# A change to a kernel

A Trainium2 kernel in Tile for eight cores. Each change is traced through the code before it is run; then its result is given, and at the end why.

## The inputs

From the reference program:

~~~python
D_MODEL = 1024
BATCH = 1
SEQ = 512
DEPTH = 2
EPS = 1e-6
D_FF = 2816
RET_HEADS = 4
RET_DK = 128
RET_DV = 256
RET_QK = RET_HEADS * RET_DK
RET_V = RET_HEADS * RET_DV
RET_CHUNK = 128
ROPE_BASE = 10000.0
DIL_CONFIGS = ((128, 1), (512, 4), (2048, 16))
DIL_HEADS_PER_GROUP = 4
DIL_HEADS = DIL_HEADS_PER_GROUP * len(DIL_CONFIGS)
DIL_DH = 128
DIL_WIDTH = DIL_HEADS * DIL_DH
DIL_OUT = DIL_HEADS_PER_GROUP * DIL_DH
N_BUCKETS = 32
MAX_DISTANCE = 1024
NEG = -1e30
IN_SIZES = (RET_QK, RET_QK, RET_V, RET_V, DIL_WIDTH, DIL_WIDTH, DIL_WIDTH, D_MODEL, D_MODEL)
IN_WIDTH = sum(IN_SIZES)
IN_SPLITS = tuple(int(s) for s in np.cumsum(IN_SIZES)[:-1])
kernel_name = "hybrid_retention_dilated_macaron_encoder"
_drawn_inputs = setup_float32
def setup_float32(seed: int = 0) -> dict:
    key = jax.random.key(0)
    ks = jax.random.split(key, 24)
    f32 = jnp.float32
    nrm = lambda k, shape, fan_in: jax.random.normal(k, shape, f32) * (fan_in ** -0.5)
    gain = lambda k, shape: 1.0 + 0.02 * jax.random.normal(k, shape, f32)
    decay_exp = (5.0 + jnp.arange(RET_HEADS, dtype=f32))[None, None, :] + \
        0.25 * jax.random.uniform(ks[9], (DEPTH, 2, RET_HEADS), f32)
    return {
        "x": jax.random.normal(ks[0], (BATCH, SEQ, D_MODEL), f32),
        "rel_bias": 0.2 * jax.random.normal(ks[1], (N_BUCKETS, DIL_HEADS), f32),
        "norm_ffn1": gain(ks[2], (DEPTH, D_MODEL)),
        "ffn1_gate": nrm(ks[3], (DEPTH, D_MODEL, D_FF), D_MODEL),
        "ffn1_up": nrm(ks[4], (DEPTH, D_MODEL, D_FF), D_MODEL),
        "ffn1_down": nrm(ks[5], (DEPTH, D_FF, D_MODEL), D_FF),
        "norm_mix": gain(ks[6], (DEPTH, D_MODEL)),
        "w_in": nrm(ks[7], (DEPTH, D_MODEL, IN_WIDTH), D_MODEL),
        "b_gate": 0.02 * jax.random.normal(ks[8], (DEPTH, 2 * D_MODEL), f32),
        "ret_decay_exp": decay_exp,
        "ret_norm": gain(ks[10], (DEPTH, RET_V)),
        "w_ret_o": nrm(ks[11], (DEPTH, RET_V, D_MODEL), RET_V),
        "dil_q_norm": gain(ks[12], (DEPTH, DIL_DH)),
        "dil_k_norm": gain(ks[13], (DEPTH, DIL_DH)),
        "w_dil_o": nrm(ks[14], (DEPTH, DIL_OUT, D_MODEL), DIL_OUT),
        "w_out": nrm(ks[15], (DEPTH, D_MODEL, D_MODEL), D_MODEL),
        "norm_ffn2": gain(ks[16], (DEPTH, D_MODEL)),
        "ffn2_gate": nrm(ks[17], (DEPTH, D_MODEL, D_FF), D_MODEL),
        "ffn2_up": nrm(ks[18], (DEPTH, D_MODEL, D_FF), D_MODEL),
        "ffn2_down": nrm(ks[19], (DEPTH, D_FF, D_MODEL), D_FF),
    }
def setup_float32(seed=0):
    import zlib
    import numpy as np
    out = dict(_drawn_inputs(seed))
    spreads = {}
    factors = {'rel_bias': 3.463,
     'norm_ffn1': 3.932,
     'norm_mix': 2.862,
     'b_gate': 8.0,
     'ret_norm': 6.281,
     'dil_q_norm': 8.0,
     'dil_k_norm': 8.0,
     'norm_ffn2': 5.128}
    for name, (base, spread) in spreads.items():
        noise = np.random.default_rng([zlib.crc32(name.encode()), seed]).standard_normal(out[name].shape)
        drawn = base * np.exp(spread * noise) if base else spread * noise
        out[name] = __import__('jax').numpy.asarray(drawn.astype(out[name].dtype))
    for name, factor in factors.items():
        out[name] = (out[name] * factor).astype(out[name].dtype)
    return out
def setup_inputs():
    return {k: jnp.asarray(v).astype(jnp.bfloat16) for k, v in setup_float32(0).items()}
~~~

## The kernel

This version passes the check below.

~~~python
import math
import numpy as np
import ml_dtypes
import concourse.bass as bass
from concourse import mybir
BF = mybir.dt.bfloat16
HF = mybir.dt.float16
F32 = mybir.dt.float32
AF = mybir.ActivationFunctionType
OP = mybir.AluOpType
AX = mybir.AxisListType
PSUM = bass.MemoryType.PSUM
DRAM = bass.MemoryType.DRAM
GROUPS = [list(range(8))]
EPS = 1e-6
L = 2
FT = [(0, 128), (128, 128), (256, 96)]
CV0, CRV, CV12, CK0, CRK, CK1, CQ, CRQ, CRG, CGA, CGB = 0, 128, 384, 640, 768, 896, 1152, 1536, 1664, 1920, 2048
WMC = 2176
def input_shard_spec():
    ax = ("core_a", "core_b", "hbm")
    return {
        "ffn1_gate": (None, None, ax),
        "ffn1_up": (None, None, ax),
        "ffn1_down": (None, None, ax),
        "ffn2_gate": (None, None, ax),
        "ffn2_up": (None, None, ax),
        "ffn2_down": (None, None, ax),
        "w_ret_o": (None, None, ax),
        "w_dil_o": (None, None, ax),
        "w_out": (None, None, ax),
    }
def _t5_bucket(rel):
    nb, max_exact = 16, 8
    ret = np.where(rel > 0, nb, 0)
    n = np.abs(rel)
    nf = np.maximum(n, 1).astype(np.float32)
    large = max_exact + (np.log(nf / np.float32(max_exact)) / np.float32(math.log(1024 / max_exact)) * np.float32(nb - max_exact)).astype(np.int32)
    large = np.minimum(large, nb - 1)
    return ret + np.where(n < max_exact, n, large)
def _consts():
    bf = ml_dtypes.bfloat16
    n = np.arange(512)
    t = (n // 128) + 4 * (n % 128)
    hot = np.zeros((2, 35, 7 * 255), np.float32)
    m = np.arange(-127, 128)
    for j in range(2):
        for ph in range(7):
            s = (ph - 2 - j) if ph < 6 else 0
            d = s + 4 * m
            col = ph * 255 + np.arange(255)
            hot[j, _t5_bucket(d), col] = 1.0
            hot[j, 32, col] = np.where(np.abs(d) <= 64, 0.0, -1e30)
            hot[j, 33, col] = np.where((d % 4 == 0) & (np.abs(d) <= 256), 0.0, -1e30)
            hot[j, 34, col] = np.where(d % 16 == 0, 0.0, -1e30)
    inv = (10000.0 ** (-np.arange(64, dtype=np.float32) / 64)).astype(np.float32)
    ang = t[None, :].astype(np.float32) * inv[:, None]
    cs = np.stack([np.concatenate([np.cos(ang)] * 2, 0), np.concatenate([np.sin(ang)] * 2, 0)], 1).astype(np.float32)
    rot = np.zeros((128, 128), np.float32)
    for i in range(64):
        rot[i + 64, i] = -1.0
        rot[i, i + 64] = 1.0
    delta = np.zeros((2, 128, 4, 256), np.float32)
    for j in range(2):
        tq = np.concatenate([t[128 * j:128 * j + 128], t[256 + 128 * j:384 + 128 * j]])
        for kb in range(4):
            tk = t[128 * kb:128 * kb + 128]
            delta[j, :, kb, :] = tq[None, :] - tk[:, None]
    eye = np.eye(128, dtype=np.float32)
    return dict(hot=hot.astype(bf), cs=cs, rot=rot.astype(np.float16), delta=delta.reshape(2, 128, 1024), eye32=eye, eyeh=eye.astype(np.float16), eye=eye.astype(bf), flip=eye[::-1].astype(bf))
def kernel(tc, ins, outs):
    nc = tc.nc
    V, S, T, G, SP = nc.vector, nc.scalar, nc.tensor, nc.gpsimd, nc.sync
    E = mybir.EngineType
    S.preload_act_table_set("natural_log_exp_and_others")
    C = {k: nc.inline_tensor(v, name="c_" + k) for k, v in _consts().items()}
    spid = SP.snap(SP.partition_id())
    sh = nc.s_assert_within(SP.snap(spid >> 1), 0, 3, skip_runtime_bounds_check_because="rank is below 8")
    gpid = G.snap(G.partition_id())
    gh = nc.s_assert_within(G.snap(gpid >> 1), 0, 3, skip_runtime_bounds_check_because="rank is below 8")
    gj = G.snap(gpid & 1, min_val=0, max_val=1)
    vj = V.snap(V.partition_id() & 1, min_val=0, max_val=1)
    from contextlib import ExitStack
    with ExitStack() as es:
        def pool(name, bufs=1, space=None):
            kw = {} if space is None else {"space": space}
            return es.enter_context(tc.tile_pool(name=name, bufs=bufs, **kw))
        cp = pool("const")
        wp = pool("w")
        ap1 = pool("act1")
        ap2 = pool("act2", 2)
        ap3 = pool("act3", 3)
        dr = pool("dram", 1, DRAM)
        pm = pool("pm", 4, PSUM)
        pS = pool("pS", 1, PSUM)
        pt = pool("pt", 1, PSUM)
        def mm(name, shape=(128, 512)):
            return pm.tile(list(shape), F32, name=name, tag="mm")
        es.enter_context(tc.manual_schedule(engines={E.PE, E.Activation, E.DVE, E.SP}))
        xt = []
        xr = ins["x"][0].rearrange("(i r) d -> r i d", r=4)
        for r in range(4):
            a = ap1.tile([128, 1024], BF, name=f"xt{r}", tag=["rt1", "rt2", "PT", "K0V"][r])
            SP.dma_start(out=a[:], in_=xr[r])
            xt.append(a)
        g1a = cp.tile([128, 8], BF, name="g1a")
        S.dma_start(out=g1a[:], in_=ins["norm_ffn1"][0].rearrange("(k p) -> p k", p=128))
        eyeh = cp.tile([128, 128], HF, name="eyeh")
        S.dma_start(out=eyeh[:], in_=C["eyeh"][:, :])
        rbl = cp.tile([35, 3], BF, name="rbl")
        G.dma_start(out=rbl[:], in_=C["eye"][93:128, 125:128])
        hot = ap1.tile([35, 1785], BF, name="hot", tag="XO")
        G.dma_start(out=hot[:], in_=C["hot"][bass.ds(gj, 1), :, :].squeeze(0))
        G.dma_start(out=rbl[0:32, :], in_=ins["rel_bias"].rearrange("b (g h) -> b g h", h=4)[:, :, bass.ds(gh, 1)].squeeze(2))
        de = cp.tile([128, 4], BF, name="de")
        for l in range(L):
            for d in range(2):
                G.dma_start(out=de[:, 2 * l + d:2 * l + d + 1], in_=ins["ret_decay_exp"][l, d, bass.ds(gh, 1)].partition_broadcast(128))
        eye = cp.tile([128, 128], BF, name="eye")
        G.dma_start(out=eye[:], in_=C["eye"][:, :])
        flip = cp.tile([128, 128], BF, name="flip")
        G.dma_start(out=flip[:], in_=C["flip"][:, :])
        eye32 = cp.tile([128, 128], F32, name="eye32")
        G.dma_start(out=eye32[:], in_=C["eye32"][:, :])
        xc = ap1.tile([128, 4, 128], BF, name="xc", tag="Q")
        for r in range(4):
            G.dma_start(out=xc[:, r, :], in_=xr[r][:, bass.ds(gpid * 128, 128)])
        gn = cp.tile([128, 32], F32, name="gn")
        gnb = cp.tile([128, 32], BF, name="gnb")
        GC = {}
        V.memset(gnb[:], 0.0)
        def ld(key, src, n):
            c = ld.c
            for l in range(L):
                GC[key, l] = c + l * (n // L)
            G.dma_start(out=gnb[:, c:c + n], in_=src)
            ld.c += n
        ld.c = 0
        for nm in ("norm_mix", "norm_ffn2", "norm_ffn1"):
            ld(nm, ins[nm][:, bass.ds(gpid * 128, 128)].rearrange("l p -> p l"), 2)
        for nm in ("dil_q_norm", "dil_k_norm"):
            ld(nm, ins[nm].rearrange("l p -> p l"), 2)
        for l in range(L):
            GC["ret", l] = ld.c
            G.dma_start(out=gnb[:, ld.c:ld.c + 2], in_=ins["ret_norm"].rearrange("l (h d p) -> l h p d", h=4, d=2)[l, bass.ds(gh, 1)].squeeze(0))
            ld.c += 2
        for l in range(L):
            GC["b", l] = ld.c
            G.dma_start(out=gnb[:, ld.c:ld.c + 2], in_=ins["b_gate"].rearrange("l (d c p) -> l c p d", d=2, c=8)[l, bass.ds(gpid, 1)].squeeze(0))
            ld.c += 2
        dl = ap1.tile([128, 1024], F32, name="dl", tag="OAD")
        G.dma_start(out=dl[:], in_=C["delta"][bass.ds(gj, 1), :, :].squeeze(0))
        roth = cp.tile([128, 128], HF, name="rot")
        G.dma_start(out=roth[:], in_=C["rot"][:, :])
        cs = cp.tile([128, 2, 512], F32, name="cs")
        G.dma_start(out=cs[:], in_=C["cs"][:, :, :])
        cso = cp.tile([128, 2, 256], F32, name="cso")
        for qb in range(2):
            G.dma_start(out=cso[:, :, 128 * qb:128 * qb + 128], in_=C["cs"][:, :, bass.ds(gj * 128 + 256 * qb, 128)])
        def gcol(nm, l, d=0):
            c = GC[nm, l] + d
            return gn[:, c:c + 1]
        def load_ffn(l, w):
            wg = wp.tile([128, 8, 352], BF, name=f"wg{w}_{l}", tag=f"wg{w}")
            wu = wp.tile([128, 8, 352], BF, name=f"wu{w}_{l}", tag=f"wu{w}")
            wd = wp.tile([128, 8, 3, 128], BF, name=f"wd{w}_{l}", tag=f"wd{w}")
            gs = ins[f"ffn{w}_gate"][l].rearrange("(k p) f -> p k f", p=128)
            us = ins[f"ffn{w}_up"][l].rearrange("(k p) f -> p k f", p=128)
            n = 2 if (l, w) == (0, 1) else 4
            for h in range(0, 8, n):
                SP.dma_start(out=wg[:, h:h + n, :], in_=gs[:, h:h + n, :])
                SP.dma_start(out=wu[:, h:h + n, :], in_=us[:, h:h + n, :])
            ds = ins[f"ffn{w}_down"][l]
            ds = ds.rearrange("(r f) d -> f r d", r=8)
            for m, (o, n) in enumerate(FT):
                SP.dma_start(out=wd[0:n, :, m, :], in_=ds[o:o + n, :, :])
            return wg, wu, wd
        def load_mix(l):
            wm = wp.tile([128, 8, WMC], BF, name=f"wm_{l}", tag="wm")
            ws = ins["w_in"][l].rearrange("(k p) c -> p k c", p=128)
            def ld(dst, n, src):
                SP.dma_start(out=wm[:, :, dst:dst + n], in_=ws[:, :, bass.ds(src, n)])
            dq, dk, dv = 3072, 3072 + 1536, 3072 + 3072
            ld(CRK, 128, sh * 128 + 512)
            ld(CRV, 256, sh * 256 + 1024)
            ld(CV0, 128, sh * 128 + dv)
            ld(CK0, 128, sh * 128 + dk)
            ld(CRQ, 128, sh * 128)
            ld(CRG, 256, sh * 256 + 2048)
            for g in range(3):
                ld(CQ + 128 * g, 128, sh * 128 + dq + 512 * g)
            ld(CK1, 128, sh * 128 + dk + 512)
            ld(CK1 + 128, 128, sh * 128 + dk + 1024)
            ld(CV12, 128, sh * 128 + dv + 512)
            ld(CV12 + 128, 128, sh * 128 + dv + 1024)
            ld(CGA, 128, spid * 128 + 7680)
            ld(CGB, 128, spid * 128 + 8704)
            wro = wp.tile([128, 8, 128], BF, name=f"wro_{l}", tag="wro")
            SP.dma_start(out=wro[:], in_=ins["w_ret_o"][l].rearrange("(k p) c -> p k c", p=128))
            wdo = wp.tile([128, 4, 128], BF, name=f"wdo_{l}", tag="wdo")
            SP.dma_start(out=wdo[:], in_=ins["w_dil_o"][l].rearrange("(k p) c -> p k c", p=128))
            wo = wp.tile([128, 8, 128], BF, name=f"wo_{l}", tag="wo")
            SP.dma_start(out=wo[:], in_=ins["w_out"][l].rearrange("(k p) c -> p k c", p=128))
            return wm, wro, wdo, wo
        wf1 = load_ffn(0, 1)
        wmix = load_mix(0)
        wf2 = load_ffn(0, 2)
        epst = cp.tile([128, 1], F32, name="epst")
        V.memset(epst[:], EPS)
        onet = cp.tile([128, 1], F32, name="onet")
        V.memset(onet[:], 1.0)
        kst = cp.tile([128, 1], F32, name="kst")
        V.memset(kst[:], math.log(128 ** -0.5))
        o1 = cp.tile([128, 128], BF, name="o1")
        V.memset(o1[:], 1.0)
        of32 = cp.tile([128, 128], F32, name="of32")
        V.memset(of32[:], 1.0)
        STT = []
        for hf in range(2):
            a = cp.tile([128, 256], F32, name=f"ST{hf}")
            V.memset(a[:], 0.0)
            STT.append(a)
        o128 = cp.tile([128, 128], BF, name="o128")
        V.memset(o128[:], 1.0 / 128)
        o256 = cp.tile([128, 128], BF, name="o256")
        V.memset(o256[:], 1.0 / 256)
        g1f = cp.tile([128, 8], F32, name="g1f")
        V.tensor_copy(g1f[:], g1a[:])
        XN = ap2.tile([128, 2, 8, 256], HF, name="XN0", tag="XN")
        fb = ap1.tile([3, 1785], BF, name="fb", tag="HA00")
        gp = dr.tile([3, 1785], BF, name="gp")
        def bias_rows():
            for i in range(4):
                w = min(510, 1785 - 510 * i)
                pb = mm(f"pb{i}")
                T.matmul(pb[0:3, 0:w], lhsT=rbl[:], rhs=hot[:, 510 * i:510 * i + w], start=True, stop=True)
                V.tensor_copy(fb[:, 510 * i:510 * i + w], pb[0:3, 0:w])
            G.dma_start(out=gp[:], in_=fb[:])
        for r in range(4):
            junk = ap1.tile([128, 1024], BF, name="junk", tag="OAR")
            ss = ap2.tile([128, 1], F32, name="ss")
            S.activation(junk[:], xt[r][:], AF.Square, accum_out=ss[:])
            S.activation(ss[:], ss[:], AF.Ln, bias=epst[:], scale=1.0 / 1024)
            S.activation(ss[:], ss[:], AF.Exp, scale=-0.5)
            xh = ap2.tile([128, 1024], HF, name="xh", tag="pr")
            V.tensor_scalar(xh[:], xt[r][:], ss[:], None, OP.mult)
            for k4 in range(2):
                ptt = pt.tile([128, 4, 128], HF, name="ptx", tag="pt") if k4 else mm("ptx").bitcast(HF)[:, 0:512].rearrange("p (a b) -> p a b", a=4)
                for k in range(4):
                    kk = 4 * k4 + k
                    T.transpose(ptt[:, k, :], xh[:, 128 * kk:128 * kk + 128], eyeh[:])
                for k in range(4):
                    kk = 4 * k4 + k
                    dst = XN[:, r // 2, kk, (r % 2) * 128:(r % 2) * 128 + 128]
                    if k % 2:
                        V.tensor_scalar(dst, ptt[:, k, :], g1f[:, kk:kk + 1], None, OP.mult)
                    else:
                        S.activation(dst, ptt[:, k, :], AF.Copy, scale=g1f[:, kk:kk + 1])
        xres = cp.tile([128, 512], F32, name="xres")
        lg = cp.tile([128, 4], F32, name="lg")
        lgn = cp.tile([128, 4], F32, name="lgn")
        bt0 = cp.tile([128, 2, 512], BF, name="bt0")
        bt12 = cp.tile([128, 256], BF, name="bt12")
        DT = [cp.tile([128, 4, 256], BF, name=f"DT{l}") for l in range(L)]
        def setup_xres():
            ptt = pt.tile([128, 4, 128], BF, name="ptx", tag="pt")
            for r in range(4):
                T.transpose(ptt[:, r, :], xc[:, r, :], eye[:])
            V.tensor_copy(xres[:], ptt[:].rearrange("p a b -> p (a b)"))
        def setup_small():
            V.tensor_copy(gn[:], gnb[:])
            c0 = GC["dil_q_norm", 0]
            V.tensor_scalar(gn[:, c0:c0 + 2], gn[:, c0:c0 + 2], 128 ** -0.5, None, OP.mult)
            c0 = GC["b", 0]
            V.tensor_scalar(gn[:, c0:c0 + 4], gn[:, c0:c0 + 4], -1.0, None, OP.mult)
            S.activation(lg[:], de[:], AF.Exp, scale=-math.log(2.0))
            S.activation(lg[:], lg[:], AF.Ln, bias=onet[:], scale=-1.0)
            V.tensor_scalar(lgn[:], lg[:], -1.0, None, OP.mult)
        def setup_bias_tiles():
            gpa = gp[:]
            for qb in range(2):
                G.dma_start(out=bt0[:, qb, :].rearrange("p (a b) -> p a b", a=4),
                            in_=bass.AP(gpa.tensor, gpa.offset + (2 - 2 * qb) * 255, [[1, 128], [255, 4], [1, 128]]))
            for g in range(2):
                G.dma_start(out=bt12[:, 128 * g:128 * g + 128],
                            in_=bass.AP(gpa.tensor, gpa.offset + (1 + g) * 1785 + 6 * 255, [[1, 128], [1, 128]]))
        def setup_decay(l, c):
            t1 = ap1.tile([128, 512], F32, name="dt1", tag="eg")
            t2 = ap1.tile([128, 512], F32, name="dt2", tag="tm")
            dc = dl[:, 512 * c:512 * c + 512]
            V.tensor_scalar(t1[:], dc, 0.0, lg[:, 2 * l:2 * l + 1], OP.max, OP.mult)
            V.tensor_scalar(t2[:], dc, 0.0, lgn[:, 2 * l + 1:2 * l + 2], OP.min, OP.mult)
            V.tensor_tensor(t1[:], t1[:], t2[:], OP.add)
            S.activation(DT[l][:, 2 * c:2 * c + 2, :], t1[:].rearrange("p (a b) -> p a b", a=2), AF.Exp, bias=kst[:])
        cnt = [0]
        def uid():
            cnt[0] += 1
            return cnt[0]
        class Exchange:
            def __init__(self, stack, outs_, n):
                self.cc = stack.enter_context(tc.collective(replica_groups=GROUPS, shared_outs=outs_, sems=n))
                self.i = 0
            def send(self, out, in_, pat="R p f -> S p R f", acquire=None):
                sem = self.cc.sems[self.i]
                self.i += 1
                inc = self.cc.remote_dma_broadcast_einops(out, in_, remote_sem=sem, repeat=pat)
                self.cc.wait_inc(sem, inc, acquire=[out if acquire is None else acquire])
        def sigmoid(dst, src, nbias=None):
            if nbias is None:
                S.activation(dst, src, AF.Exp, scale=-1.0)
            else:
                S.activation(dst, src, AF.Exp, bias=nbias, scale=-1.0)
            S.activation(dst, dst, AF.Ln, bias=onet[0:dst.shape[0], :])
            S.activation(dst, dst, AF.Exp, scale=-1.0)
        def hidden(gu, n, hf, m):
            e = ap3.tile([128, 256], F32, name="e")
            sigmoid(e[0:n, :], gu[0:n, 0:256])
            s = ap3.tile([128, 256], F32, name="sg")
            V.tensor_tensor(s[0:n, :], e[0:n, :], gu[0:n, 0:256], OP.mult)
            H = ap1.tile([128, 256], HF, name=f"H{uid()}", tag=f"H{hf}{m}")
            V.scalar_tensor_tensor(H[0:n, :], s[0:n, :], 1.0 / 64, gu[0:n, 256:512], OP.mult, OP.mult)
            return H
        def newXN():
            return ap2.tile([128, 2, 8, 256], HF, name=f"XN{uid()}", tag="XN")
        class Norm:
            def __init__(self, ex, gain, XNn):
                self.ex, self.gain, self.XNn = ex, gain, XNn
                self.sq = {}
            def square(self, hf):
                sq = self.sq[hf] = ap2.tile([128, 256], BF, name="nsq")
                S.activation(sq[:], xres[:, 256 * hf:256 * hf + 256], AF.Square)
            def stats(self, hf):
                st = mm("st")
                T.matmul(st[:, 0:256], lhsT=o1[:], rhs=self.sq[hf][:], start=True, stop=True)
                row = ap2.tile([1, 256], F32, name="row")
                V.tensor_copy(row[:], st[0:1, 0:256])
                self.ex.send(STT[hf][0:8, :], row[:], "R p f -> S (R p) f", acquire=STT[hf][:])
            def apply(self, hf):
                rp = mm("rp")
                T.matmul(rp[:, 0:256], lhsT=of32[:], rhs=STT[hf][:], start=True, stop=True)
                rb = ap2.tile([128, 256], F32, name="rb")
                S.activation(rb[:], rp[:, 0:256], AF.Ln, bias=epst[:], scale=1.0 / 1024)
                S.activation(rb[:], rb[:], AF.Exp, scale=-0.5)
                pl = ap1.tile([128, 256], HF, name=f"pl{uid()}", tag=f"pl{hf}")
                V.scalar_tensor_tensor(pl[:], xres[:, 256 * hf:256 * hf + 256], self.gain, rb[:], OP.mult, OP.mult)
                self.ex.send(self.XNn[:, hf], pl[:])
        def ffn(XN, w, gain, XNn, first=False, FA=None):
            wg, wu, wd = w
            with ExitStack() as st:
                HA = [[ap1.tile([128, 8, 256], HF, name=f"HA{uid()}", tag=f"HA{hf}{m}") for m in range(3)] for hf in range(2)]
                shared = [HA[hf][m][:] for hf in range(2) for m in range(3)]
                if FA is None:
                    ex = Exchange(st, shared + [STT[0][:], STT[1][:], XNn[:, 0], XNn[:, 1]], 10)
                    nx = Norm(ex, gain, XNn)
                else:
                    ex = Exchange(st, shared + [f[:] for f in FA], 8)
                for hf in range(2):
                    if first and hf == 0:
                        gus = [mm("gu") for _ in range(3)]
                        for k in range(8):
                            for m, (o, n) in enumerate(FT):
                                T.matmul(gus[m][0:n, 0:256], lhsT=wg[:, k, o:o + n], rhs=XN[:, hf, k, :], start=k == 0, stop=k == 7, skip_group_check=True)
                                T.matmul(gus[m][0:n, 256:512], lhsT=wu[:, k, o:o + n], rhs=XN[:, hf, k, :], start=False, stop=k == 7, skip_group_check=True)
                    for m, (o, n) in enumerate(FT):
                        if first and hf == 0:
                            gu = gus[m]
                        else:
                            gu = mm("gu")
                            for k in range(8):
                                T.matmul(gu[0:n, 0:256], lhsT=wg[:, k, o:o + n], rhs=XN[:, hf, k, :], start=k == 0, stop=k == 7)
                            for k in range(8):
                                T.matmul(gu[0:n, 256:512], lhsT=wu[:, k, o:o + n], rhs=XN[:, hf, k, :], start=k == 0, stop=k == 7)
                        H = hidden(gu, n, hf, m)
                        ex.send(HA[hf][m][0:n], H[0:n, :], acquire=HA[hf][m][:])
                        if first and hf == 1:
                            if m == 0:
                                setup_xres()
                                setup_small()
                            else:
                                setup_decay(0, m - 1)
                dps = [None, None]
                def down(hf, ms):
                    if dps[hf] is None:
                        dps[hf] = mm("dps")
                    for m in ms:
                        o, n = FT[m]
                        for r in range(8):
                            T.matmul(dps[hf][:, 0:256], lhsT=wd[0:n, r, m, :], rhs=HA[hf][m][0:n, r, :], start=m == 0 and r == 0, stop=m == 2 and r == 7)
                def resid(hf):
                    xs = xres[:, 256 * hf:256 * hf + 256]
                    V.scalar_tensor_tensor(xs, dps[hf][:, 0:256], 32.0, xs, OP.mult, OP.add)
                if FA is None:
                    down(0, (0, 1, 2))
                    resid(0)
                    nx.square(0)
                    down(1, (0,))
                    nx.stats(0)
                    down(1, (1, 2))
                    resid(1)
                    nx.square(1)
                    nx.apply(0)
                    nx.stats(1)
                    nx.apply(1)
                    if first:
                        setup_decay(1, 0)
                        setup_decay(1, 1)
                else:
                    down(0, (0, 1, 2))
                    resid(0)
                    down(1, (0, 1))
                    final(ex, FA, 0)
                    down(1, (2,))
                    resid(1)
                    final(ex, FA, 1)
        ovw = outs[0][0].rearrange("(i r) d -> r i d", r=4)
        def final(ex, FA, hf):
            pf = mm("pf")
            for b in range(2):
                T.transpose(pf[:, 128 * b:128 * b + 128], xres[:, 256 * hf + 128 * b:256 * hf + 128 * b + 128], eye32[:])
            fo = ap1.tile([128, 2, 128], BF, name=f"fo{hf}")
            V.tensor_copy(fo[:].rearrange("p a b -> p (a b)"), pf[:, 0:256])
            ex.send(FA[hf][:], fo[:], "R p b f -> S p b R f")
            for b in range(2):
                SP.dma_start(out=ovw[2 * hf + b], in_=FA[hf][:, b, :, :].rearrange("p r f -> p (r f)"))
        class Rms:
            def __init__(self, src, gain):
                self.src, self.gain, self.n = src, gain, src.shape[1]
                self.sq = ap3.tile([128, 512], BF, name="sq")
                S.activation(self.sq[:, 0:self.n], src, AF.Square)
            def mm(self):
                self.ms = mm("ms")
                T.matmul(self.ms[:, 0:self.n], lhsT=o128[:], rhs=self.sq[:, 0:self.n], start=True, stop=True)
                return self
            def end(self, dst):
                rr = ap2.tile([128, 512], F32, name="rr")
                n = self.n
                S.activation(rr[:, 0:n], self.ms[:, 0:n], AF.Ln, bias=epst[:])
                S.activation(rr[:, 0:n], rr[:, 0:n], AF.Exp, scale=-0.5)
                V.scalar_tensor_tensor(dst, self.src, self.gain, rr[:, 0:n], OP.mult, OP.mult)
        class Rope:
            def __init__(self, src, c, s):
                self.src, self.c, self.s, self.n = src, c, s, src.shape[1]
                self.qs = ap2.tile([128, 512], HF, name="qs")
                S.activation(self.qs[:, 0:self.n], src, AF.Copy)
            def mm(self):
                self.jq = mm("jq")
                T.matmul(self.jq[:, 0:self.n], lhsT=roth[:], rhs=self.qs[:, 0:self.n], start=True, stop=True)
                return self
            def end(self, dst):
                n = self.n
                t1 = ap1.tile([128, 512], F32, name="rt1")
                t2 = ap1.tile([128, 512], F32, name="rt2")
                V.tensor_tensor(t1[:, 0:n], self.src, self.c, OP.mult)
                V.tensor_tensor(t2[:, 0:n], self.jq[:, 0:n], self.s, OP.mult)
                V.tensor_tensor(dst, t1[:, 0:n], t2[:, 0:n], OP.add)
        def mix(l, XN, w, gain, XNn):
            wm, wro, wdo, wo = w
            with ExitStack() as st:
                OAR = [ap1.tile([128, 8, 2, 128], HF, name=f"OAR{qb}", tag=["OAR", "HA10"][qb]) for qb in range(2)]
                OAD = [ap1.tile([128, 8, 128], HF, name=f"OAD{qb}", tag=["OAD", "HA01"][qb]) for qb in range(2)]
                MA = [ap1.tile([128, 8, 256], HF, name=f"MA{jj}", tag=["HA11", "HA12"][jj]) for jj in range(2)]
                ex = Exchange(st, [a[:] for a in OAR + OAD + MA] + [STT[0][:], STT[1][:], XNn[:, 0], XNn[:, 1]], 10)
                nx = Norm(ex, gain, XNn)
                P3 = pS.tile([128, 1536], F32, name="P3a", tag="P3")
                prk, pk, prg = P3[:, 0:512], P3[:, 512:1024], P3[:, 1024:1536]
                XO = ap1.tile([128, 8, 256], HF, name="XO")
                VR = ap1.tile([128, 4, 384], HF, name="VR")
                K0 = ap1.tile([128, 512], HF, name="K0")
                RK = ap1.tile([128, 512], HF, name="RK")
                RQ = ap1.tile([128, 256], HF, name="RQ")
                Q = ap1.tile([128, 3, 256], HF, name="Q")
                K12 = ap1.tile([128, 2, 256], HF, name="K12")
                V12 = ap1.tile([128, 2, 256], HF, name="V12")
                def proj(ps, col, X):
                    for k in range(8):
                        T.matmul(ps, lhsT=wm[:, k, col:col + 128], rhs=X[:, k, :], start=k == 0, stop=k == 7, skip_group_check=True)
                def vrv(b):
                    pv = mm("pv")
                    for k in range(8):
                        T.matmul(pv[:, 0:384], lhsT=XN[:, b // 2, k, (b % 2) * 128:(b % 2) * 128 + 128], rhs=wm[:, k, CV0:CV0 + 384], start=k == 0, stop=k == 7)
                    if b % 2:
                        V.tensor_copy(VR[:, b, :], pv[:, 0:384])
                    else:
                        S.activation(VR[:, b, :], pv[:, 0:384], AF.Copy)
                def own(qb):
                    V.tensor_copy(XO[:, :, 128 * qb:128 * qb + 128], XN[:, qb, :, bass.ds(vj * 128, 128)])
                proj(prk[:, 0:256], CRK, XN[:, 0])
                vrv(0)
                vrv(1)
                own(0)
                proj(pk[:, 0:256], CK0, XN[:, 0])
                proj(prk[:, 256:512], CRK, XN[:, 1])
                rk = Rope(prk, cs[:, 0, :], cs[:, 1, :])
                own(1)
                vrv(2)
                rk.mm().end(RK[:])
                vrv(3)
                prq = mm("prq")
                proj(prq[:, 0:256], CRQ, XO)
                rq = Rope(prq[:, 0:256], cso[:, 0, :], cso[:, 1, :])
                proj(pk[:, 256:512], CK0, XN[:, 1])
                rq.mm().end(RQ[:])
                k0 = Rms(pk, gcol("dil_k_norm", l))
                proj(prg[:, 0:256], CRG, XO)
                k0.mm().end(K0[:])
                PT = ap1.tile([128, 4, 256], BF, name="PT")
                for i in range(2):
                    sp = mm("sp")
                    for kk in range(2):
                        kb = 2 * i + kk
                        T.matmul(sp[:, 256 * kk:256 * kk + 256], lhsT=RK[:, 128 * kb:128 * kb + 128], rhs=RQ[:], start=True, stop=True)
                    V.tensor_tensor(PT[:, 2 * i:2 * i + 2, :], sp[:].rearrange("p (a b) -> p a b", a=2), DT[l][:, 2 * i:2 * i + 2, :], OP.mult)
                proj(prg[:, 256:512], CRG + 128, XO)
                eg = ap1.tile([128, 512], F32, name="eg")
                sigmoid(eg[:], prg)
                pq = mm("pq")
                proj(pq[:, 0:256], CQ, XO)
                ro = mm("ro")
                for d in range(2):
                    for kb in range(4):
                        T.matmul(ro[:, 256 * d:256 * d + 256], lhsT=VR[:, kb, 128 + 128 * d:256 + 128 * d], rhs=PT[:, kb, :], start=kb == 0, stop=kb == 3)
                rsq = ap3.tile([128, 512], BF, name="sq")
                S.activation(rsq[:], ro[:], AF.Square)
                V.tensor_tensor(eg[:], eg[:], prg, OP.mult)
                proj(pq[:, 256:512], CQ + 128, XO)
                ms = mm("ms")
                for d in range(2):
                    T.matmul(ms[:, 0:256], lhsT=o256[:], rhs=rsq[:, 256 * d:256 * d + 256], start=d == 0, stop=d == 1)
                rr = ap2.tile([128, 512], F32, name="rr")
                S.activation(rr[:, 0:256], ms[:, 0:256], AF.Ln, bias=epst[:])
                S.activation(rr[:, 0:256], rr[:, 0:256], AF.Exp, scale=-0.5)
                OBR = ap1.tile([128, 2, 2, 128], HF, name="OBR")
                for d in range(2):
                    tt = ap2.tile([128, 256], F32, name="rtt")
                    V.scalar_tensor_tensor(tt[:], ro[:, 256 * d:256 * d + 256], gcol("ret", l, d), rr[:, 0:256], OP.mult, OP.mult)
                    V.tensor_tensor(OBR[:, :, d, :], tt[:].rearrange("p (a b) -> p a b", a=2), eg[:, 256 * d:256 * d + 256].rearrange("p (a b) -> p a b", a=2), OP.mult)
                for qb in range(2):
                    ex.send(OAR[qb][:].rearrange("p a b c -> p a (b c)"), OBR[:, qb].rearrange("p b c -> p (b c)"))
                q01 = Rms(pq[:], gcol("dil_q_norm", l))
                pq2 = mm("pq2")
                proj(pq2[:, 0:256], CQ + 256, XO)
                q2 = Rms(pq2[:, 0:256], gcol("dil_q_norm", l))
                q01.mm().end(Q[:, 0:2, :].rearrange("p a b -> p (a b)"))
                pk2 = mm("pk2")
                proj(pk2[:, 0:256], CK1, XO)
                q2.mm().end(Q[:, 2, :])
                proj(pk2[:, 256:512], CK1 + 128, XO)
                k12 = Rms(pk2[:], gcol("dil_k_norm", l))
                pv = mm("pv12")
                for b in range(2):
                    for k in range(8):
                        T.matmul(pv[:, 256 * b:256 * b + 256], lhsT=XO[:, k, 128 * b:128 * b + 128], rhs=wm[:, k, CV12:CV12 + 256], start=k == 0, stop=k == 7)
                    if b == 0:
                        k12.mm().end(K12[:].rearrange("p a b -> p (a b)"))
                V.tensor_copy(V12[:].rearrange("p a b -> p (a b)"), pv[:])
                sc = pS.tile([128, 1536], F32, name="sc", tag="P3")
                OBD = ap1.tile([128, 256], HF, name="OBD")
                prs, dens = [], []
                for qb in range(2):
                    qs = slice(128 * qb, 128 * qb + 128)
                    a, b = (0, 512) if qb == 0 else (1024, 768)
                    T.matmul(sc[:, a:a + 512], lhsT=flip[:], rhs=bt0[:, qb, :], start=True, stop=False, skip_group_check=True)
                    T.matmul(sc[:, a:a + 512], lhsT=Q[:, 0, qs], rhs=K0[:], start=False, stop=True, skip_group_check=True)
                    T.matmul(sc[:, b:b + 256], lhsT=flip[:], rhs=bt12[:], start=True, stop=False, skip_group_check=True)
                    T.matmul(sc[:, b:b + 128], lhsT=Q[:, 1, qs], rhs=K12[:, 0, qs], start=False, stop=True, skip_group_check=True)
                    T.matmul(sc[:, b + 128:b + 256], lhsT=Q[:, 2, qs], rhs=K12[:, 1, qs], start=False, stop=True, skip_group_check=True)
                    src = sc[:, 768 * qb:768 * qb + 768]
                    nm = ap2.tile([128, 1], F32, name="nm")
                    V.tensor_reduce(nm[:], src, AX.X, OP.max, negate=True)
                    pr = ap2.tile([128, 768], HF, name="pr")
                    den = ap2.tile([128, 1], F32, name="den")
                    S.activation(pr[:], src, AF.Exp, bias=nm[:], accum_out=den[:])
                    prs.append(pr)
                    dens.append(den)
                EG = ap1.tile([128, 2, 2, 256], F32, name="EG", tag="HA02")
                def gates(hf):
                    pg = mm("pg")
                    proj(pg[:, 0:256], CGA, XN[:, hf])
                    proj(pg[:, 256:512], CGB, XN[:, hf])
                    return pg
                def gsig(hf, pg):
                    for d in range(2):
                        sigmoid(EG[:, hf, d, :], pg[:, 256 * d:256 * d + 256], gcol("b", l, d))
                def soft(qb):
                    V.reciprocal(dens[qb][:], dens[qb][:])
                    V.tensor_scalar(prs[qb][:], prs[qb][:], dens[qb][:], None, OP.mult)
                def pv_(qb):
                    pr = prs[qb]
                    ptp = pt.tile([128, 6, 128], HF, name="ptp", tag="pt")
                    for i in range(6):
                        T.transpose(ptp[:, i, :], pr[:, 128 * i:128 * i + 128], eyeh[:])
                    pts = ap2.tile([128, 6, 128], HF, name="pts")
                    S.activation(pts[:, 0:3, :], ptp[:, 0:3, :], AF.Copy)
                    V.tensor_copy(pts[:, 3:6, :], ptp[:, 3:6, :])
                    return pts
                def ov_(qb, pts):
                    ov = mm("ov")
                    for i in range(6):
                        c = i if qb == 0 else (i - 2) % 6
                        lv = VR[:, c, 0:128] if c < 4 else V12[:, qb, 128 * (c - 4):128 * (c - 4) + 128]
                        T.matmul(ov[:, 0:128], lhsT=lv, rhs=pts[:, i, :], start=i == 0, stop=i == 5)
                    V.tensor_copy(OBD[:, 128 * qb:128 * qb + 128], ov[:, 0:128])
                    ex.send(OAD[qb][:], OBD[:, 128 * qb:128 * qb + 128])
                soft(0)
                soft(1)
                pg0 = gates(0)
                pts0 = pv_(0)
                gsig(0, pg0)
                pg1 = mm("pg")
                proj(pg1[:, 0:256], CGA, XN[:, 1])
                ov_(0, pts0)
                pts1 = pv_(1)
                proj(pg1[:, 256:512], CGB, XN[:, 1])
                ov_(1, pts1)
                gsig(1, pg1)
                P3 = pS.tile([128, 1536], F32, name="P3c", tag="P3")
                py = [P3[:, 512 * jj:512 * jj + 512] for jj in range(2)]
                for jj in range(2):
                    for k in range(8):
                        T.matmul(py[jj][:, 0:256], lhsT=wro[:, k, :], rhs=OAR[jj][:, 2 * (k // 2):2 * (k // 2) + 2, k % 2, :], start=k == 0, stop=k == 7, skip_group_check=True)
                for jj in range(2):
                    for k in range(4):
                        T.matmul(py[jj][:, 256:512], lhsT=wdo[:, k, :], rhs=OAD[jj][:, 2 * k:2 * k + 2, :], start=k == 0, stop=k == 3, skip_group_check=True)
                    tm = ap1.tile([128, 2, 256], F32, name="tm")
                    V.tensor_tensor(tm[:], EG[:, jj], py[jj].rearrange("p (a b) -> p a b", a=2), OP.mult)
                    mg = ap1.tile([128, 256], HF, name=f"mg{jj}")
                    V.tensor_tensor(mg[:], tm[:, 0, :], tm[:, 1, :], OP.add)
                    ex.send(MA[jj][:], mg[:])
                pw = [mm("pw"), mm("pw")]
                def out(jj):
                    for k in range(8):
                        T.matmul(pw[jj][:, 0:256], lhsT=wo[:, k, :], rhs=MA[jj][:, k, :], start=k == 0, stop=k == 7)
                    xs = xres[:, 256 * jj:256 * jj + 256]
                    V.tensor_tensor(xs, xs, pw[jj][:, 0:256], OP.add)
                out(0)
                nx.square(0)
                nx.stats(0)
                out(1)
                nx.square(1)
                nx.apply(0)
                nx.stats(1)
                nx.apply(1)
        bias_rows()
        setup_bias_tiles()
        for l in range(L):
            XM = newXN()
            ffn(XN, wf1, gcol("norm_mix", l), XM, first=l == 0)
            if l + 1 < L:
                wf1 = load_ffn(l + 1, 1)
            X2 = newXN()
            mix(l, XM, wmix, gcol("norm_ffn2", l), X2)
            if l + 1 < L:
                wmix = load_mix(l + 1)
                XN = newXN()
                ffn(X2, wf2, gcol("norm_ffn1", l + 1), XN)
                wf2 = load_ffn(l + 1, 2)
            else:
                FA = [ap1.tile([128, 2, 8, 128], BF, name=f"FA{hf}", tag=["OAR", "OAD"][hf]) for hf in range(2)]
                ffn(X2, wf2, None, None, FA=FA)
~~~

## The check

Each version is built for the chip and then run in the instruction-level simulator with its race detector on. The run must end, and the outputs must be finite and agree with the reference within bounds. A version can fail by a data race, a semaphore race, a deadlock, NaN or inf, wrong values, a read of memory that it has not written, or a refusal by the build. The simulator fills memory that was never written with NaN and refuses most reads of bytes that still belong to an earlier tile. Tile gives a tile its slot at its first write; tiles of one tag take their slots in the order in which the code first writes them, while other ready work may be reordered; a deadlock over slots is found when the kernel is built. The race detector takes semaphore waits and drains, with what follows from them, as order. Queue order serves between TensorE's matmuls and transposes, except in the row-tile case below; on another engine it does not order a compute instruction's write after an earlier compute instruction's read, whatever the distance. It also counts as data races, when nothing orders them, two engines on one PSUM bank and 32-partition quadrant, reads included; two matmuls from different row tiles of one tiling mode into one bank and quadrant; and two Pool instructions in which different Q7 cores both read or both write the same 16 partitions, the cores being counted from each operand's start partition. A wait on an engine's compute instruction covers its earlier compute instructions. Most reads of SBUF or PSUM bytes last written under another tensor's name are refused, padding included.

## Change 1, to the kernel above

~~~diff
--- before.py
+++ after.py
@@ -13,6 +13,7 @@
 DRAM = bass.MemoryType.DRAM
 GROUPS = [list(range(8))]
 EPS = 1e-6
+AHEAD = 3
 L = 2
 FT = [(0, 128), (128, 128), (256, 96)]
 CV0, CRV, CV12, CK0, CRK, CK1, CQ, CRQ, CRG, CGA, CGB = 0, 128, 384, 640, 768, 896, 1152, 1536, 1664, 1920, 2048
@@ -55,7 +56,7 @@
             hot[j, 34, col] = np.where(d % 16 == 0, 0.0, -1e30)
     inv = (10000.0 ** (-np.arange(64, dtype=np.float32) / 64)).astype(np.float32)
     ang = t[None, :].astype(np.float32) * inv[:, None]
-    cs = np.stack([np.concatenate([np.cos(ang)] * 2, 0), np.concatenate([np.sin(ang)] * 2, 0)], 1).astype(np.float32)
+    cs = np.stack([np.concatenate([np.cos(ang)] * 2, 0), np.concatenate([np.sin(ang)] * 2, 0)], 1).astype(np.float16)
     rot = np.zeros((128, 128), np.float32)
     for i in range(64):
         rot[i + 64, i] = -1.0
@@ -67,7 +68,7 @@
             tk = t[128 * kb:128 * kb + 128]
             delta[j, :, kb, :] = tq[None, :] - tk[:, None]
     eye = np.eye(128, dtype=np.float32)
-    return dict(hot=hot.astype(bf), cs=cs, rot=rot.astype(np.float16), delta=delta.reshape(2, 128, 1024), eye32=eye, eyeh=eye.astype(np.float16), eye=eye.astype(bf), flip=eye[::-1].astype(bf))
+    return dict(hot=hot.astype(bf), cs=cs, rot=rot.astype(np.float16), delta=delta.reshape(2, 128, 1024).astype(np.float16), eye32=eye, eyeh=eye.astype(np.float16), eye=eye.astype(bf), flip=eye[::-1].astype(bf))
 def kernel(tc, ins, outs):
     nc = tc.nc
     V, S, T, G, SP = nc.vector, nc.scalar, nc.tensor, nc.gpsimd, nc.sync
@@ -103,10 +104,10 @@
             a = ap1.tile([128, 1024], BF, name=f"xt{r}", tag=["rt1", "rt2", "PT", "K0V"][r])
             SP.dma_start(out=a[:], in_=xr[r])
             xt.append(a)
-        g1a = cp.tile([128, 8], BF, name="g1a")
-        S.dma_start(out=g1a[:], in_=ins["norm_ffn1"][0].rearrange("(k p) -> p k", p=128))
+        g1r = ap1.tile([128, 1024], BF, name="g1r", tag="VR")
+        G.dma_start(out=g1r[:], in_=ins["norm_ffn1"][0].partition_broadcast(128))
         eyeh = cp.tile([128, 128], HF, name="eyeh")
-        S.dma_start(out=eyeh[:], in_=C["eyeh"][:, :])
+        G.dma_start(out=eyeh[:], in_=C["eyeh"][:, :])
         rbl = cp.tile([35, 3], BF, name="rbl")
         G.dma_start(out=rbl[:], in_=C["eye"][93:128, 125:128])
         hot = ap1.tile([35, 1785], BF, name="hot", tag="XO")
@@ -148,18 +149,24 @@
             GC["b", l] = ld.c
             G.dma_start(out=gnb[:, ld.c:ld.c + 2], in_=ins["b_gate"].rearrange("l (d c p) -> l c p d", d=2, c=8)[l, bass.ds(gpid, 1)].squeeze(0))
             ld.c += 2
-        dl = ap1.tile([128, 1024], F32, name="dl", tag="OAD")
+        dl = ap1.tile([128, 1024], HF, name="dl", tag="OAD")
         G.dma_start(out=dl[:], in_=C["delta"][bass.ds(gj, 1), :, :].squeeze(0))
         roth = cp.tile([128, 128], HF, name="rot")
         G.dma_start(out=roth[:], in_=C["rot"][:, :])
-        cs = cp.tile([128, 2, 512], F32, name="cs")
+        cs = cp.tile([128, 2, 512], HF, name="cs")
         G.dma_start(out=cs[:], in_=C["cs"][:, :, :])
-        cso = cp.tile([128, 2, 256], F32, name="cso")
+        cso = cp.tile([128, 2, 256], HF, name="cso")
         for qb in range(2):
             G.dma_start(out=cso[:, :, 128 * qb:128 * qb + 128], in_=C["cs"][:, :, bass.ds(gj * 128 + 256 * qb, 128)])
         def gcol(nm, l, d=0):
             c = GC[nm, l] + d
             return gn[:, c:c + 1]
+        queue = []
+        def wload(out, in_):
+            one = SP.dma_start(out=out, in_=in_)
+            if len(queue) >= AHEAD:
+                tc.add_manual_dep(one.ins, queue[-AHEAD].name, mybir.DependencyInfo(mybir.DependencyClass.Sync, mybir.DependencyReason.DATA), reason="few weight loads in flight")
+            queue.append(one.ins)
         def load_ffn(l, w):
             wg = wp.tile([128, 8, 352], BF, name=f"wg{w}_{l}", tag=f"wg{w}")
             wu = wp.tile([128, 8, 352], BF, name=f"wu{w}_{l}", tag=f"wu{w}")
@@ -168,18 +175,18 @@
             us = ins[f"ffn{w}_up"][l].rearrange("(k p) f -> p k f", p=128)
             n = 2 if (l, w) == (0, 1) else 4
             for h in range(0, 8, n):
-                SP.dma_start(out=wg[:, h:h + n, :], in_=gs[:, h:h + n, :])
-                SP.dma_start(out=wu[:, h:h + n, :], in_=us[:, h:h + n, :])
+                wload(wg[:, h:h + n, :], gs[:, h:h + n, :])
+                wload(wu[:, h:h + n, :], us[:, h:h + n, :])
             ds = ins[f"ffn{w}_down"][l]
             ds = ds.rearrange("(r f) d -> f r d", r=8)
             for m, (o, n) in enumerate(FT):
-                SP.dma_start(out=wd[0:n, :, m, :], in_=ds[o:o + n, :, :])
+                wload(wd[0:n, :, m, :], ds[o:o + n, :, :])
             return wg, wu, wd
         def load_mix(l):
             wm = wp.tile([128, 8, WMC], BF, name=f"wm_{l}", tag="wm")
             ws = ins["w_in"][l].rearrange("(k p) c -> p k c", p=128)
             def ld(dst, n, src):
-                SP.dma_start(out=wm[:, :, dst:dst + n], in_=ws[:, :, bass.ds(src, n)])
+                wload(wm[:, :, dst:dst + n], ws[:, :, bass.ds(src, n)])
             dq, dk, dv = 3072, 3072 + 1536, 3072 + 3072
             ld(CRK, 128, sh * 128 + 512)
             ld(CRV, 256, sh * 256 + 1024)
@@ -196,15 +203,14 @@
             ld(CGA, 128, spid * 128 + 7680)
             ld(CGB, 128, spid * 128 + 8704)
             wro = wp.tile([128, 8, 128], BF, name=f"wro_{l}", tag="wro")
-            SP.dma_start(out=wro[:], in_=ins["w_ret_o"][l].rearrange("(k p) c -> p k c", p=128))
+            wload(wro[:], ins["w_ret_o"][l].rearrange("(k p) c -> p k c", p=128))
             wdo = wp.tile([128, 4, 128], BF, name=f"wdo_{l}", tag="wdo")
-            SP.dma_start(out=wdo[:], in_=ins["w_dil_o"][l].rearrange("(k p) c -> p k c", p=128))
+            wload(wdo[:], ins["w_dil_o"][l].rearrange("(k p) c -> p k c", p=128))
             wo = wp.tile([128, 8, 128], BF, name=f"wo_{l}", tag="wo")
-            SP.dma_start(out=wo[:], in_=ins["w_out"][l].rearrange("(k p) c -> p k c", p=128))
+            wload(wo[:], ins["w_out"][l].rearrange("(k p) c -> p k c", p=128))
             return wm, wro, wdo, wo
         wf1 = load_ffn(0, 1)
         wmix = load_mix(0)
-        wf2 = load_ffn(0, 2)
         epst = cp.tile([128, 1], F32, name="epst")
         V.memset(epst[:], EPS)
         onet = cp.tile([128, 1], F32, name="onet")
@@ -224,10 +230,8 @@
         V.memset(o128[:], 1.0 / 128)
         o256 = cp.tile([128, 128], BF, name="o256")
         V.memset(o256[:], 1.0 / 256)
-        g1f = cp.tile([128, 8], F32, name="g1f")
-        V.tensor_copy(g1f[:], g1a[:])
         XN = ap2.tile([128, 2, 8, 256], HF, name="XN0", tag="XN")
-        fb = ap1.tile([3, 1785], BF, name="fb", tag="HA00")
+        fb = ap1.tile([3, 1785], BF, name="fb", tag="OAR")
         gp = dr.tile([3, 1785], BF, name="gp")
         def bias_rows():
             for i in range(4):
@@ -235,27 +239,31 @@
                 pb = mm(f"pb{i}")
                 T.matmul(pb[0:3, 0:w], lhsT=rbl[:], rhs=hot[:, 510 * i:510 * i + w], start=True, stop=True)
                 V.tensor_copy(fb[:, 510 * i:510 * i + w], pb[0:3, 0:w])
-            G.dma_start(out=gp[:], in_=fb[:])
-        for r in range(4):
+        def norm0(r):
             junk = ap1.tile([128, 1024], BF, name="junk", tag="OAR")
             ss = ap2.tile([128, 1], F32, name="ss")
             S.activation(junk[:], xt[r][:], AF.Square, accum_out=ss[:])
             S.activation(ss[:], ss[:], AF.Ln, bias=epst[:], scale=1.0 / 1024)
             S.activation(ss[:], ss[:], AF.Exp, scale=-0.5)
             xh = ap2.tile([128, 1024], HF, name="xh", tag="pr")
-            V.tensor_scalar(xh[:], xt[r][:], ss[:], None, OP.mult)
+            V.scalar_tensor_tensor(xh[:], xt[r][:], ss[:], g1r[:], OP.mult, OP.mult)
+            return xh
+        def turn0(r, xh):
             for k4 in range(2):
-                ptt = pt.tile([128, 4, 128], HF, name="ptx", tag="pt") if k4 else mm("ptx").bitcast(HF)[:, 0:512].rearrange("p (a b) -> p a b", a=4)
+                ptt = mm("ptx").bitcast(HF)[:, 0:512].rearrange("p (a b) -> p a b", a=4)
                 for k in range(4):
                     kk = 4 * k4 + k
                     T.transpose(ptt[:, k, :], xh[:, 128 * kk:128 * kk + 128], eyeh[:])
-                for k in range(4):
-                    kk = 4 * k4 + k
-                    dst = XN[:, r // 2, kk, (r % 2) * 128:(r % 2) * 128 + 128]
-                    if k % 2:
-                        V.tensor_scalar(dst, ptt[:, k, :], g1f[:, kk:kk + 1], None, OP.mult)
-                    else:
-                        S.activation(dst, ptt[:, k, :], AF.Copy, scale=g1f[:, kk:kk + 1])
+                dst = XN[:, r // 2, 4 * k4:4 * k4 + 4, (r % 2) * 128:(r % 2) * 128 + 128]
+                if k4:
+                    V.tensor_copy(dst, ptt)
+                else:
+                    S.activation(dst, ptt, AF.Copy)
+        xhs = {0: norm0(0)}
+        for r in range(4):
+            if r < 3:
+                xhs[r + 1] = norm0(r + 1)
+            turn0(r, xhs[r])
         xres = cp.tile([128, 512], F32, name="xres")
         lg = cp.tile([128, 4], F32, name="lg")
         lgn = cp.tile([128, 4], F32, name="lgn")
@@ -277,12 +285,13 @@
             S.activation(lg[:], lg[:], AF.Ln, bias=onet[:], scale=-1.0)
             V.tensor_scalar(lgn[:], lg[:], -1.0, None, OP.mult)
         def setup_bias_tiles():
+            SP.dma_start(out=gp[:], in_=fb[:])
             gpa = gp[:]
             for qb in range(2):
-                G.dma_start(out=bt0[:, qb, :].rearrange("p (a b) -> p a b", a=4),
+                SP.dma_start(out=bt0[:, qb, :].rearrange("p (a b) -> p a b", a=4),
                             in_=bass.AP(gpa.tensor, gpa.offset + (2 - 2 * qb) * 255, [[1, 128], [255, 4], [1, 128]]))
             for g in range(2):
-                G.dma_start(out=bt12[:, 128 * g:128 * g + 128],
+                SP.dma_start(out=bt12[:, 128 * g:128 * g + 128],
                             in_=bass.AP(gpa.tensor, gpa.offset + (1 + g) * 1785 + 6 * 255, [[1, 128], [1, 128]]))
         def setup_decay(l, c):
             t1 = ap1.tile([128, 512], F32, name="dt1", tag="eg")
@@ -376,6 +385,8 @@
                             if m == 0:
                                 setup_xres()
                                 setup_small()
+                                bias_rows()
+                                setup_bias_tiles()
                             else:
                                 setup_decay(0, m - 1)
                 dps = [None, None]
@@ -640,11 +651,11 @@
                 nx.apply(0)
                 nx.stats(1)
                 nx.apply(1)
-        bias_rows()
-        setup_bias_tiles()
         for l in range(L):
             XM = newXN()
             ffn(XN, wf1, gcol("norm_mix", l), XM, first=l == 0)
+            if l == 0:
+                wf2 = load_ffn(0, 2)
             if l + 1 < L:
                 wf1 = load_ffn(l + 1, 1)
             X2 = newXN()
~~~

### Trace

1. The hunks, in order.
- A constant `AHEAD = 3` is added.
- `cs` and `delta` constants become fp16, and tiles `cs`, `cso`, `dl` become HF. `dl` keeps tag "OAD".
- `g1a`/`g1f` go. `g1r` [128,1024] BF takes tag "VR" and is loaded on `G`. `eyeh` moves to `G`.
- `wload` wraps weight loads with a manual dependency on the load three back.
- `load_ffn(0, 2)` moves after the first `ffn`.
- `fb` moves from tag "HA00" to "OAR".
- The first norm is split into `norm0`/`turn0`, skewed by one. Gain is applied before the transposes, and every `ptx` now uses tag "mm".
- The `gp` store and the `bt0`/`bt12` loads move to `SP`. `bias_rows` and `setup_bias_tiles` move into the first `ffn`, at hf 1, m 0.

2. Do the fp16 constants hold their values and dtypes? `delta` is a difference of values in 0..511, so fp16 holds it exactly. cos and sin round at about 2^-11, comparable with the fp16 rotated results already in use. The DMAs run on `G` from fp16 DRAM to HF tiles, so no cast arises. `t2 = self.jq * self.s` has one PSUM input and one HF SBUF input. The Trainium skill says VectorE computes in fp32 and converts operands, and the pointer scalars `lg`, `lgn` remain fp32. Closed.

3. Is `g1r` right in shape and lifetime? `ins["norm_ffn1"][0]` is [1024]; broadcast gives [128,1024], 2048 bytes against VR's 4*384*2 = 3072. Its readers are the four `V.scalar_tensor_tensor(xh[:], xt[r][:], ss[:], g1r[:], ...)`. The next VR tile is first written in `vrv(0)` of `mix`, whose matmuls need the `XM` produced by the first `ffn`. The column of `g1r` is the model index, which is what `kk*128 + p` meant for `g1f`. The value x·rstd·g stays far below fp16's maximum, since the gain is about 4. Same numbers, other place.

4. Can the skewed norm lock over slots? `xh` has tag "pr" with two slots. The order is norm0(0), norm0(1), turn0(0), norm0(2), turn0(1), norm0(3), turn0(2), turn0(3).
- First trip: xh0 and xh1 take the two slots.
- Middle: xh2 needs xh0 released, which needs the eight transposes of turn0(0). Those stand earlier in the code and need only xh0, `eyeh` and "mm" slots.
- On `V` the order is xh0, xh1, copy(0, k4=1), xh2. The copy needs PE only.
- Last: xh3 takes xh1's slot after turn0(1), and turn0(3) follows.

`ss` also has two slots: ss2 needs ss0 free, whose last reader is the xh0 instruction. `junk` has one slot, written by ACT and never read. No cycle.

5. Are the `ptx` tiles sound? Each is 512 HF of a 2 KiB bank, so 1024 bytes, with two per r and four "mm" slots. Four unit-step transposes of 128 even columns fill aligned words, as the Trainium skill asks of a PE transpose with 2-byte elements. The whole 4x128 is then read by `V.tensor_copy(dst, ptt)` or `S.activation(dst, ptt, AF.Copy)`. `dst` is [128,4,128] with row step 256, matching `ptt`. Only one engine reads each bank, after the transposes. Each 128-column quarter is written under that tile before the read.

6. Does `fb` on "OAR" collide? It needs 3570 bytes; OAR0 is 8*2*128*2 = 4096. The order of first writes is junk ×4, `fb`, then OAR0 in `mix`. The first `ffn`'s exchange shares HA00..HA12, STT and XN, not OAR. So `fb` lives inside that `ffn` without touching a shared buffer; leaving "HA00" there would have been a conflict, and the hunk avoids it. `hot` sits in "XO", next written by `own(0)` in `mix`; `dl` sits in "OAD", next taken by OAD0 in `mix`. Both are read earlier, in the first `ffn`.

7. Does `bias_rows` inside `ffn` lock PSUM? At hf 1, m 0, the three `gus` and one `gu` have their last readers in `hidden`, placed before. pb0..pb3 take the "mm" slots in turn, each freed by its `V.tensor_copy`. The `gu` of m = 1 follows pb3. `setup_xres` still uses "pt", with no older unreleased tile. The inputs `rbl` and `hot` come from `G` loads that depend on no later work.

8. Is the DRAM trip through `gp` ordered? `SP.dma_start(out=gp[:], in_=fb[:])` is followed by four reads built on `gpa.tensor`. The Trainium skill says queue order does not make a later DMA see an earlier one's bytes, so a semaphore must stand between. `gp` is a pool tile, and Tile tracks read-after-write by tile access, emitting the wait. The reads name that tile's tensor, with unchanged offsets: the last one starts at 2*1785+1530 = 5100, and its highest index is 5100+127+127 = 5354, below 5355. Neither direction casts, so the hardware path on `SP` is legal.

9. Does `wload` produce a cycle? `tc.add_manual_dep(one.ins, queue[-AHEAD].name, ...)` runs before the append, so for load 3 `queue[-3]` is load 0; for load 4 it is load 1. The newer instruction is the dependent side, the sense in which an edge runs "to" the earlier instruction. An older load earlier on the same `SP` queue never waits for a newer one. Middle trip: loads for `wf1` of layer 1 wait for PE's last use of wg1 in `ffn` layer 0, earlier in code. The `gp` store and bias loads stand on `SP` before them and after `wmix`, and wait only on `fb`. Nothing in the first `ffn` needs `wf2`.

10. Is `wf2` bound and filled before use? It is assigned at l == 0, before `ffn(X2, wf2, ...)`; its tags wg2, wu2, wd2 are new then. The later `wf2 = load_ffn(l + 1, 2)` is unchanged. PE waits on the tile's writes.

11. Space: the const pool loses 3 KiB and the "OAD" slot falls from 4096 to 2048 bytes; nothing grows.

12. Weighing: no step ends in a fault. The riskiest new access is the `SP` read of `gp` after the `SP` store. It is closed by `gpa = gp[:]` keeping the read on the tracked tile. Residual doubt lies with the direction and form of the manual dependency. The forecast is a pass.

Verdict before the run: it passes the check (chance of passing: 83 in 100).

### Result

The version passed the check.

## Why change 1 passed

A near version deadlocked:

~~~text
concourse.bass_interp.DeadlockException: Deadlock detected!
Tile gu_470 (needed by I-471, InstMatmult from kernel.py::379) is waiting for a slot of tag 'mm' of pool 'pm' (bufs=4); all of that tag's slots are held by pb0_453, pb1_456, pb2_459, pb3_462.
Tile fb_238 (needed by I-455, InstTensorCopy from kernel.py::241) is waiting for a slot of tag 'HA00' of pool 'act1' (bufs=1); all of that tag's slots are held by HA2_324.
If the tiles on a line above must be live at the same time, raise bufs= for their tag or give some of them another tag.
[cut]
~~~

From that version to this one:

~~~diff
--- before.py
+++ after.py
@@ -232,5 +232,5 @@
         V.memset(o256[:], 1.0 / 256)
         XN = ap2.tile([128, 2, 8, 256], HF, name="XN0", tag="XN")
-        fb = ap1.tile([3, 1785], BF, name="fb", tag="HA00")
+        fb = ap1.tile([3, 1785], BF, name="fb", tag="OAR")
         gp = dr.tile([3, 1785], BF, name="gp")
         def bias_rows():
~~~

The place that could most easily have broken is `fb`'s slot, because `bias_rows()` now runs inside the first `ffn`, at hf 1, m 0.

In the near version `fb` had tag "HA00". HA2_324 is the first `HA` tile of that `ffn` (hf 0, m 0) and took the only slot at its first write. Its readers are the `down(0, ...)` matmuls, coded after the loop over `hf`. The message shows the cycle. The first `V.tensor_copy(fb[...], ...)`, I-455, waits for HA2_324. pb0_453 to pb3_462 then keep all four "mm" slots, since only those copies free them. gu_470, of the next m, gets none. The matmuls of `down` that would release HA2_324 follow it in TensorE's manual order, so nothing moves.

With `tag="OAR"` the slot's first writes are four `junk` tiles, then `fb`, then OAR0 of `mix`. `junk` is written by ACT and read by nothing; `fb` is released by `SP.dma_start(out=gp[:], in_=fb[:])`, which needs nothing from `mix`. The first `ffn` has no other tile of that tag. The copies run, the `pb` tiles are freed and `gu` proceeds.

The deciding rule is that a tile takes its slot at first write and waits for the previous holder's last access. It comes from the check's statement of Tile and from the message.

On a chip. No chip run of this version is shown, and a pass in the simulator leaves that open.

The trace in hindsight. Step 6 decided it: `fb` in "OAR" meets no live tile of the first `ffn`, and "HA00" would have conflicted. It did not follow that conflict to the cycle through the four "mm" slots.

False steps:
- Step 1, "every `ptx` now uses tag "mm"": `setup_xres` keeps "pt".
- Step 3, "Same numbers": the gain now enters before a single fp16 rounding; before there were two.
- Step 9, "wait only on `fb`": the four bias loads wait on the `gp` store.
- Step 11, "falls from 4096 to 2048 bytes": the last `FA` tile has tag "OAD" and needs 2*8*128*2 = 4096, so the slot stays 4096.

Step 9's reading of the manual dependency's direction was a guess. The pass shows that these edges close no cycle, and that the `gp` round trip is ordered for the checker.

To carry over. When a block that writes a scratch tile moves into a phase, check that its tag's slot is not held by a tile of that phase whose last reader comes later on an engine that the block itself holds up, here through the four "mm" slots.
